# A change to a kernel

A Trainium2 kernel in raw Bass. Each change is traced through the code before it is run; then its result is given, and at the end why.

## The inputs

From the reference program:

~~~python
D_MODEL = 1024
BATCH = 1
SEQ = 256
DEPTH = 1
CHUNK = 64
Q_BLOCK = 128
HEAD_DIM = 64
N_HEADS_SB = 8
N_HEADS_FOX = 8
D_SB = N_HEADS_SB * HEAD_DIM
D_FOX = N_HEADS_FOX * HEAD_DIM
N_BRANCH = 2
IN_SIZES = (D_SB, D_SB, D_SB, D_SB,
            D_FOX, D_FOX, D_FOX, D_FOX,
            N_HEADS_FOX,
            N_BRANCH * D_MODEL)
D_IN = sum(IN_SIZES)
EPS = 1e-6
NEG_BIG = -1e30
D_MIX = D_MODEL
D_ATTN = D_MIX // 2
D_CONV = D_MIX - D_ATTN
N_HEADS = D_ATTN // HEAD_DIM
N_KV = 2
HPG = N_HEADS // N_KV
KV_DIM = N_KV * HEAD_DIM
N_MIX_GROUPS = D_MIX // HEAD_DIM
CONV_WIDTH = 3
CMP_LEN = 32
CMP_STRIDE = 16
CMP_HIDDEN = 256
SLC_LEN = 64
N_SELECT = 16
WINDOW = 512
N_BUCKETS = 32
MAX_DISTANCE = 128
N_GROUPS = 8
EXPERTS_PER_GROUP = 8
N_EXPERTS = N_GROUPS * EXPERTS_PER_GROUP
TOP_K = 2
D_EXPERT = D_MODEL // 2
MOE_BLOCK = 128
FORCED_SCORE = 1e4
N_IN = D_ATTN + 6 * KV_DIM + 3 * N_HEADS + 3 * D_CONV
_drawn_inputs = setup_inputs
def setup_inputs(seed=0):
    out = dict(first_inputs(seed))
    for name, value in second_inputs(seed + 1).items():
        if name != "x":
            out[name + "_2"] = value
    return out
def setup_inputs(seed=0):
    import zlib
    import numpy as np
    out = dict(_drawn_inputs(seed))
    spreads = {}
    factors = {'b_ada': 2.997,
     'norm_g': 5.418,
     'b_gate': 8.0,
     'b_ada_2': 3.965,
     'norm1_w_2': 5.784,
     'q_norm_w_2': 8.0,
     'k_norm_w_2': 8.0,
     'cmp_pos_k_2': 8.0,
     'cmp_pos_v_2': 3.098,
     'out_norm_w_2': 7.397,
     'norm2_w_2': 7.453,
     'b_group_2': 8.0,
     'b_expert_2': 8.0}
    for name, (base, spread) in spreads.items():
        noise = np.random.default_rng([zlib.crc32(name.encode()), seed]).standard_normal(out[name].shape)
        drawn = base * np.exp(spread * noise) if base else spread * noise
        out[name] = jnp.asarray(drawn.astype(out[name].dtype))
    for name, factor in factors.items():
        out[name] = (out[name] * factor).astype(out[name].dtype)
    return out
~~~

## The kernel

This version passes the check below. Parts that the changes do not touch are left out, as marked.

~~~python
from contextlib import ExitStack
import numpy as np
import concourse.bass as bass
from concourse import mybir
ALU = mybir.AluOpType
ACT = mybir.ActivationFunctionType
F32 = mybir.dt.float32
I32 = mybir.dt.int32
AX = mybir.AxisListType.X
P = 128
T = 256
TI = T // P
D = 1024
DC = D // P
# ... lines 15 to 17 left out
EPS = 1e-6
NEG = -1e30
QSCALE = HD ** -0.5
NCMP = (T - 32) // 16 + 1
# ... lines 22 to 25 left out
ROUNDS = MAIN + 2 * T // SLOTS // ITEMS
# ... lines 27 to 62 left out
def build(nc, t, out):
    with ExitStack() as ctx:
        def sb(name, cols, dt=F32, parts=P):
            return ctx.enter_context(nc.sbuf_tensor(name, [parts, cols], dt))
        def sem(name):
            return ctx.enter_context(nc.semaphore(name))
        ps = ctx.enter_context(nc.psum_tensor("ps", [P, 8, W5], F32))
# ... lines 70 to 77 left out
        flex = sb("flex", 4096)
        hT, zS, PT = flex[:, 0:DC * T], flex[:, 2048:2816], flex[:, 2816:3584]
# ... lines 80 to 100 left out
        ssum = sb("ssum", 24)
# ... lines 102 to 185 left out
        ST_GATES, ST_MOD2, ST_BIAS, ST_WR = (16 * n for n in (1, 2, 3, 4))
        LD_GATES, LD_MOD2, LD_BIAS, LD_CW, LD_WR = (16 * n for n in (1, 2, 10, 13, 14))
        def landed(k, fill):
            return k * (16 * GROUPS) + 16 * (fill + 1)
        ada_in = [[sem(f"ada_in{h}{k}") for k in range(4)] for h in range(2)]
        top_in = [sem(f"top_in{q}") for q in range(2)]
        h0_a, h0_v = sem("h0_a"), sem("h0_v")
        ring_in = [sem(f"ring_in{s}") for s in range(RING)]
        mring_in = [sem(f"mring_in{s}") for s in range(2 * ITEMS)]
        mring_free = sem("mring_free")
        first_in = [sem(f"first_in{j}") for j in range(3)]
        last_in = [sem(f"last_in{j}") for j in range(3)]
        second_free, third_in = sem("second_free"), sem("third_in")
        first_free, t_y, t_ye = sem("first_free"), sem("t_y"), sem("t_ye")
        (ld_id, ld_cst, ld_x, ld_rowsA, ld_rowsB, ld_rows1, ld_small, ld_grow, ld_pool, st_pool, st_out) = [
            sem(n) for n in ("ld_id", "ld_cst", "ld_x", "ld_rowsA", "ld_rowsB", "ld_rows1", "ld_small", "ld_grow",
                             "ld_pool", "st_pool", "st_out")]
        (ms_done, xn_done, xt_done, hta_done, htv_done, ab_done, mod_raw, cols_tr, c1_ok, colB_ok,
         c2_e, c2_ok, ab_ok, ab2_ok) = [
            sem(n) for n in ("ms_done", "xn_done", "xt_done", "hta_done", "htv_done", "ab_done",
                             "mod_raw", "cols_tr", "c1_ok", "colB_ok", "c2_e", "c2_ok", "ab_ok", "ab2_ok")]
        unit_done = [sem("unit_done0"), sem("unit_done1")]
        unit_free = [sem("unit_free0"), sem("unit_free1")]
        (misc_done, misc_free, mod_ok, mod2_sum, tr_done, tr_free, e_sig) = [
            sem(n) for n in ("misc_done", "misc_free", "mod_ok", "mod2_sum", "tr_done", "tr_free", "e_sig")]
        (st_half, st_z, st_zc, st_ln, st_L, st_Lm, st_c, st_w, st_pv) = [
            sem(n) for n in ("st_half", "st_z", "st_zc", "st_ln", "st_L", "st_Lm", "st_c", "st_w", "st_pv")]
        (fx_u, fx_z, fx_m, fx_p, fx_r, fx_fs, fx_sc, fx_pv) = [
            sem(n) for n in ("fx_u", "fx_z", "fx_m", "fx_p", "fx_r", "fx_fs", "fx_sc", "fx_pv")]
        names = ("f_e f_l f_lf ya_ok mg_ok x_ok sq_ok qk_ok cp_T cp_X cp_h cp_e cp_H cp_w2 cp_v cp_k cp_z cp_s "
                 "cp_x cp_p cp_n cv_w sh_in0 rb_ok pad_ok sh_in1 ld_bg bg_ok").split()
        (f_e, f_l, f_lf, ya_ok, mg_ok, x_ok, sq_ok, qk_ok, cp_T, cp_X, cp_h, cp_e, cp_H, cp_w2, cp_v, cp_k, cp_z,
         cp_s, cp_x, cp_p, cp_n, cv_w, sh_in0, rb_ok, pad_ok, sh_in1, ld_bg, bg_ok) = [sem(n) for n in names]
        (r_lg, r_s, r_e, r_A, r_rk, r_nb, r_st, r_ci, r_it, ids_ok, r_rn, r_xn) = [
            sem(n) for n in ("r_lg", "r_s", "r_e", "r_A", "r_rk", "r_nb", "r_st", "r_ci", "r_it", "ids_ok", "r_rn", "r_xn")]
        gr_sum = sem("gr_sum")
# ... lines 222 to 228 stand in the diff
        dve_ch, act_ch = sem("dve_chain"), sem("act_chain")
        def colchunk(w, c0, n=W5):
            return w[:, c0:c0 + n].rearrange("(c p) n -> p c n", p=P), (DC, n)
        w_in, w_in2 = t["w_in"][0], t["w_in_2"][0]
        ada, ada2 = t["w_ada"][0], t["w_ada_2"][0]
        ada_home = [ar(8192 * (1 - h), 8192).rearrange("p (c s n) -> p c s n", c=DC, s=2) for h in range(2)]
        chunks = []
        PROJ0, MODQ = len(chunks), 10
        proj_cols = [512, 0, 1024, 1536, 2560, 2048, 3072, 3584] + [4104 + n * W5 for n in range(4)]
        for q in range(12):
            chunks += [colchunk(w_in, proj_cols[q])] + ([colchunk(ada2, (q - 1) * W5)] if 1 <= q <= MODQ else [])
        ADAG = len(chunks)
        chunks += [colchunk(ada, n * W5) for n in (4, 5)]
        WO = len(chunks)
        for w in (t["w_o_sb"][0], t["w_o_fox"][0]):
            chunks.append((w.rearrange("(c p) n -> p c n", p=P), (4, 1024)))
        WOUT = len(chunks)
        chunks += [colchunk(t["w_out"][0], n * W5) for n in range(2)]
        KV = len(chunks)
        chunks += [colchunk(w_in2, 512), colchunk(w_in2, 1024, 280), colchunk(w_in2, 0)]
        CONV0 = len(chunks)
        chunks.append(colchunk(w_in2, 1304 + W5))
        CMP = len(chunks)
        for w in (t["cmp_k_w1_2"][0], t["cmp_v_w1_2"][0]):
            chunks.append((w.rearrange("(j p) n -> p j n", p=P), (16, 256)))
        CONV = len(chunks)
        chunks += [colchunk(w_in2, 1304 + 2 * W5), colchunk(ada2, 10 * W5), colchunk(ada2, 11 * W5),
                   colchunk(w_in2, 1304)]
        conv_chunk = (CONV0, CONV, CONV + 3)
        WO2 = len(chunks)
        chunks += [colchunk(t["w_out_2"][0], n * W5) for n in range(2)]
        NCH = len(chunks)
        def proj(q):
            return PROJ0 + (0 if q == 0 else 2 * q - 1 if q <= MODQ else MODQ + q)
        def mod2(q):
            return PROJ0 + 2 * q + 2 if q < MODQ else CONV + 1 + q - MODQ
# ... lines 265 to 289 left out
        hT3 = hT[:].rearrange("p (c t) -> p c t", c=DC)
# ... lines 291 to 317 left out
        MS, VA, RS, TM = (stat[:, k * 72:(k + 1) * 72] for k in range(4))
        SM, MX, CO = (soft[:, k * 32:(k + 1) * 32] for k in range(3))
        NRM = [(2, P), (2, P), (2, P), (12, P), (12, P), (2, 16), (16, P), (16, P), (1, P), (1, P)]
        NO = [sum(w for w, _ in NRM[:k]) for k in range(len(NRM) + 1)]
# ... lines 322 to 324 left out
        def _(sp):
# ... lines 326 to 363 left out
            def load_columns(e, expert, j, c0, c1, signal):
                q = group_of(1, 2)[0][e]
                src = w2[expert:expert + 1].rearrange("o (p r) n -> p r (o n)", p=P)[:, j, c0:c1]
                sp.dma_start(mslot(q)[:, j * D + c0:j * D + c1], src).then_inc(signal or mring_in[q], 16)
# ... lines 368 to 383 left out
            for g, e, (signal, value) in ((0, 2, (cp_p, 1)), (0, 3, (cp_p, 1)),
                                          (0, 1, read_by[NCH - 3]), (0, 0, read_by[NCH - 4]),
                                          (1, 1, read_by[NCH - 2]), (1, 2, read_by[NCH - 1]), (1, 3, (r_lg, 2))):
# ... lines 387 to 412 left out
            def pair(k, ex, last=False):
                for n in range(2 * GROUPS):
                    sp.wait_ge(mring_free, k * (2 * GROUPS) + (n - 1))
                    if last and n == 2 * GROUPS - 1:
# ... lines 417 to 419 left out
                        for j, c0, c1, signal in ((2, 0, W5, last_in[2]), (3, 0, W5, last_in[2]), (2, W5, D, half_in),
                                                  (3, W5, W5 + 256, piece_in), (3, W5 + 256, D, None)):
                            for e in range(ITEMS):
                                load_columns(e, ex[ITEMS + e], j, c0, c1, signal)
# ... lines 424 to 437 left out
            for m, (i, c0, c1) in enumerate(((slice(0, TI), 0, W5), (slice(0, TI), W5, W5 + 256),
# ... lines 439 to 443 left out
                sp.dma_start(out3[:, i, c0:c1], x3[:, i, c0:c1]).then_inc(st_out, 16)
            sp.wait_ge(st_out, 64)
        @block.tensor
        def _(pe):
# ... lines 448 to 467 left out
            def mod_product(n, bank, done):
                chunk_in(n)
                for c in range(DC):
                    j = c % 4
                    mm = pe.matmul(ps[32 * j:32 * j + 32, bank, :], c32[:, c * 32:(c + 1) * 32], cview(n)[:, c, :],
                                   start=c < 4, stop=c >= 4, skip_group_check=True)
                mm.then_inc(done, 1)
            def keep_clock(n, bank):
                for _ in range(n):
                    pe.matmul(ps[:, bank, 0:256], IDN, cst[:, 0:256], start=True, stop=True)
            def to_features(src3, i, k):
# ... lines 479 to 482 left out
                mm.then_inc(xt_done, 1)
# ... lines 484 to 508 left out
            def first_unit(u, h, between=None):
# ... lines 510 to 515 left out
                for m2 in range(2):
# ... lines 517 to 519 left out
                    for c in range(4 * h, 4 * h + 4):
                        if u == 0 and m2 == 0:
                            first_ready(c)
                        mm = pe.matmul(ps[:, FIRST_BANKS[u], m2 * 256:(m2 + 1) * 256], cview(n)[:, c, o:o + P],
                                       hT3[:, c, :], start=c == 0 and m2 == 0, stop=c == DC - 1, skip_group_check=True)
# ... lines 525 to 546 left out
            def stationary_unit(n, half, between=None, moving=hT3, kc_=DC):
# ... lines 548 to 564 left out
            def f_logits(i):
                if i == 0:
                    misc_bank()
                for c in range(DC):
                    mm = pe.matmul(ps[:, 7, i * 8:(i + 1) * 8], hT3[:, c, i * P:(i + 1) * P],
# ... lines 570 to 594 left out
            def stick_scores(m):
# ... lines 596 to 602 left out
                for first in range(2):
# ... lines 604 to 607 left out
                    mm2 = pe.matmul(Z_late[:, b1, :], k1[:, P:T], q1[:, P:T], start=first == 0, **kw)
# ... lines 609 to 642 left out
            def fox_scores(m):
# ... lines 644 to 653 left out
                for b, (k, q) in enumerate(kq):
                    pe.matmul(ps[:, 2 + b, P:384], q[:, P:T], k[:, 0:T], start=False, stop=True, **kw).then_inc(fx_z, 1)
# ... lines 656 to 679 left out
            for u in range(3, 26):
                if 3 < u < 24:
# ... lines 682 to 692 left out
                    else:
                        token_unit(hT3, half, cview(n), DC, between=between)
# ... lines 695 to 735 left out
            token_unit(hT3, 0, cview(WOUT), DC, between=lambda: pe.wait_ge(mg_ok, 4))
            chunk_in(WOUT + 1)
            token_unit(hT3, 0, cview(WOUT + 1), DC)
            token_unit(hT3, 1, cview(WOUT), DC)
            token_unit(hT3, 1, cview(WOUT + 1), DC, between=lambda: to_features(xn3, 0, 3))
            for i in range(TI):
                pe.wait_ge(hta_done, 3 + i)
                pe.wait_ge(htv_done, 3 + i)
                for k in range(3):
                    if i == 0:
                        chunk_in(KV + k)
                    token_unit(hT3, i, cview(KV + k), DC, chunks[KV + k][1][1],
# ... lines 748 to 772 left out
            def conv_input(j, c0=0, c1=DC):
# ... lines 774 to 778 left out
                for c in range(c0, c1):
                    mm = pe.matmul(ps[:, i, :], hT3[:, c, i * P:(i + 1) * P], cview(conv_chunk[k])[:, c, :], start=c == 0,
                                   stop=c == DC - 1, skip_group_check=True)
                if c1 == DC:
# ... lines 783 to 787 left out
            def attn_scores(w):
# ... lines 789 to 794 left out
                for g, (q, k) in enumerate(qk):
                    pe.matmul(ps[:, 2 + g, P:384], q[:, P:T], k[:, 0:T], start=False, stop=True,
# ... lines 797 to 880 left out
                            mm = pe.matmul(ps[:, 7, o:o + 32], qkT3[:, m, i * P:(i + 1) * P], kcT, start=True, stop=True)
                    mm.then_inc(cp_z, 1)
                if w == 9:
                    pe.wait_ge(tr_free, c_tr)
                    for i in range(TI):
                        for g in range(2):
                            mm = pe.matmul(ps[:, 5 + i, g * 256:(g + 1) * 256], PcT4[:, i, g, :], Vbd3[:, g, :],
                                           start=False, stop=False, skip_group_check=True)
                    mm.then_inc(cp_p, 1)
            def mixed_features(half, i):
                pe.wait_ge(xn_done, 5 + 2 * half + i)
                for c in range(4):
                    mm = pe.transpose(ps[:, (5, 2)[half] + i, c * P:(c + 1) * P],
                                      xn3[:, i, (4 * half + c) * P:(4 * half + c + 1) * P], IDN)
                mm.then_inc(xt_done, 1)
            conv_input(5, 0, 7)
            for i in range(TI):
                mixed_features(0, i)
            conv_input(5, 7, DC)
            pe.wait_ge(hta_done, 5)
            banks = []
            for n in range(2):
                chunk_in(WO2 + n)
                banks.append(unit_bank())
                for c in range(4):
                    pe.matmul(ps[:, banks[n], :], hT3[:, c, 0:P], cview(WO2 + n)[:, c, :], start=c == 0, stop=False,
                              skip_group_check=True)
                    if n == 1 and c == 3:
                        for i in range(TI):
                            mixed_features(1, i)
            pe.wait_ge(hta_done, 6)
            for n in range(2):
                for c in range(4, DC):
                    mm = pe.matmul(ps[:, banks[n], :], hT3[:, c, 0:P], cview(WO2 + n)[:, c, :], start=False,
                                   stop=c == DC - 1, skip_group_check=True)
                mm.then_inc(unit_done[banks[n]], 1)
# ... lines 917 to 929 stand in the diff
                return mm
            pe.wait_ge(htv_done, 5)
            pe.wait_ge(hta_done, 7)
            x_features(0, 0)
            token_unit(hT3, 1, cview(WO2), DC)
# ... lines 935 to 953 stand in the diff
            pe.matmul(ps[:, 7, RK:RK + 64], cc(C_LT), A3[:, 0, :], start=True, stop=True)
            pe.matmul(ps[:, 7, RK + 64:RK + P], cc(C_ONE), A3[:, 0, :], start=True, stop=False)
            pe.wait_ge(hx_a, 4)
            pe.wait_ge(x_ok, 8)
            for k in range(2):
                pe.wait_ge(mod2_sum, MODQ + k + 1)
                mm = pe.matmul(ps[:, 2 - k, :], cc(C_ONE), mod2b[k][:], start=True, stop=True)
            mm.then_inc(gr_sum, 1)
            keep_clock(6, 0)
            pe.wait_ge(r_A, 2)
            pe.matmul(ps[:, 7, RK + 64:RK + P], cc(C_LT), A3[:, 1, :], start=False, stop=True).then_inc(r_rk, 1)
            keep_clock(1, 0)
            def expert_counts():
                for i in range(TI):
                    mm = pe.matmul(ps[0:64, 3, CNT:CNT + 1], A3[:, i, :], cst[:, C_ONE:C_ONE + 1], start=i == 0, stop=i == 1)
                mm.then_inc(r_rk, 1)
            def block_starts():
                pe.wait_ge(r_nb, 1)
                pe.matmul(ps[:, 3, 0:64], nb128[0:64, :], cst[0:64, C_LT:C_LT + 64], start=True, stop=True)
                pe.matmul(ps[:, 3, 64:65], nb128[0:64, :], cst[0:64, C_ONE:C_ONE + 1], start=True, stop=True)
                pe.matmul(ps[0:64, 3, 65:66], cst[0:64, C_LE:C_LE + 64], nb128[0:64, 0:1], start=True,
                          stop=True).then_inc(r_st, 1)
            def block_experts():
                pe.wait_ge(r_ci, 1)
                pe.matmul(ps[0:1, 3, 66:82], cst[0:64, C_ONE:C_ONE + 1], cmpi[0:64, 0:16], start=True,
                          stop=True).then_inc(r_it, 1)
            def last_outputs(it, slots, fill, k):
                def part(j, c0, c1, bank):
                    for e in range(ITEMS):
                        mm = pe.matmul(ps[32 * e:32 * e + 32, bank, 0:c1 - c0],
                                       actT3[:, j, 32 * e:32 * e + 32], mslot(slots[e])[:, j * D + c0:j * D + c1],
                                       start=j == 0, stop=j == 3, skip_group_check=True)
                    return mm
                def combine(c0, c1, banks):
                    for i in range(TI):
                        mm = pe.matmul(ps[:, banks[i], 0:c1 - c0], wc3[:, i, :], ye[:, c0:c1], start=True, stop=True)
                        if i == 1 or c1 == D:
# ... lines 991 to 1015 left out
            def round_(k, half, first=False, last=False, second=False):
                it = k * 2 + half
                pe.wait_ge(m_sel, it + 1)
                def gather(c0, c1):
                    for c in range(c0, c1):
# ... lines 1021 to 1026 left out
                for g in range(2):
# ... lines 1028 to 1039 left out
                    for c in range(DC):
# ... lines 1041 to 1043 left out
                        if g == 0 and c % 4 == 0:
                            pe.wait_ge(m_xa, it * 2 + (1 + c // 4))
                            pe.wait_ge(m_xv, it * 2 + (1 + c // 4))
# ... lines 1047 to 1103 left out
        def _(act):
            n_ch = [0]
            def link(ins):
                n_ch[0] += 1
                ins.then_inc(act_ch, 1)
                act.wait_ge(act_ch, n_ch[0])
# ... lines 1110 to 1113 left out
            def squares(out_, src, width, acc_):
                act.activation(out_, src, ACT.Square, scale=width ** -0.5, accum_out=acc_).then_inc(ms_done, 1)
                n_ms[0] += 1
            def to_hT(a, i, k, bank=(2, 5)):
                act.wait_ge(xt_done, k)
                for c in range(4):
                    dst, src = hT3[:, c, i * P:(i + 1) * P], ps[:, bank[i], c * P:(c + 1) * P]
                    if a is None:
                        ins = act.copy(dst, src)
# ... lines 1123 to 1128 left out
            for i in range(TI):
                squares(xn3[:, i, :], x3[:, i, :], D, ssum[:, i:i + 1])
            def first_features(h):
                act.wait_ge(ab_ok, h + 1)
                act.wait_ge(xt_done, 2)
                for c in range(4 * h, 4 * h + 4):
                    act.activation(hT3[:, c, 0:P], ps[:, 2 + h, (c % 4) * P:(c % 4 + 1) * P], ACT.Identity,
# ... lines 1136 to 1143 left out
            def unit_copy(u):
# ... lines 1145 to 1147 left out
                if q in (0, 4):
                    ins = act.copy(kT[q // 4][:, half * W5:(half + 1) * W5], src)
                elif q in (1, 5):
                    ins = act.mul(qT[q // 4][:, half * W5:(half + 1) * W5], src, QSCALE)
                else:
                    ins = act.copy(v3[q // 4][:, half, :], src)
                ins.then_inc(unit_free[u % 2], 1)
            def block_squares(i, n):
                act.wait_ge(x_ok, 2 * i + n + 1)
                if n_ms[0] > 2:
                    act.wait_ge(ms_done, n_ms[0])
                o = 4 + 4 * i + 2 * n
                squares(JA, x3[:, i, n * W5:(n + 1) * W5], D, ssum[:, o:o + 1])
                squares(JB, xn3[:, i, n * W5:(n + 1) * W5], D, ssum[:, o + 1:o + 2])
# ... lines 1162 to 1184 left out
            def p_copy(b, pv_need):
# ... lines 1186 to 1188 left out
                act.copy(zb(PT, b), ps[:, 4, 0:384]).then_inc(tr_free, 1)
# ... lines 1190 to 1196 left out
            for u in range(26):
# ... lines 1198 to 1202 left out
                if u < 24:
# ... lines 1204 to 1206 left out
                    elif q in (3, 7):
# ... lines 1208 to 1211 left out
                        act.copy(Zt[:, (u % 2) * W5:(u % 2 + 1) * W5], ps[:, u % 2, :]).then_inc(unit_free[u % 2], 1)
# ... lines 1213 to 1244 left out
            for i in range(TI):
                for k in range(3):
# ... lines 1247 to 1249 left out
                    if k == 0:
                        s4 = src[:, 0:256].rearrange("p (kv g d) -> p kv g d", kv=2, g=2)
                        for a in range(2):
                            for kv in range(2):
                                act.copy(kvd6[:, i, kv, :, a, :], s4[:, kv, :, :])
                        act.copy(vS4[:, 0, i, :], src[:, 384:512]).then_inc(cp_v, 1)
                        act.copy(QK4[:, i, 8:10, :], src[:, 256:384].rearrange("p (h d) -> p h d", h=2)) \
# ... lines 1257 to 1259 left out
                    elif k == 1:
                        act.copy(vS4[:, 1, i, :], src[:, 128:256])
                        act.copy(QK4[:, i, 10:12, :], src[:, 0:128].rearrange("p (h d) -> p h d", h=2))
                        act.activation(G3[:, i * 24:(i + 1) * 24], src[:, 256:280], ACT.Exp, scale=-1.0) \
                            .then_inc(unit_free[u % 2], 1)
                    else:
                        for g in range(2):
                            ins = act.copy(QK4[:, i, g:8:2, :],
# ... lines 1268 to 1283 left out
            def conv_copy(i):
                u = 42 + i
                unit_wait(u)
                act.copy(cu3[:, i, :], ps[:, u % 2, :]).then_inc(unit_free[u % 2], 1)
# ... lines 1288 to 1295 left out
            for w in range(10):
# ... lines 1297 to 1312 left out
                if w == 2:
                    act.wait_ge(tr_done, trs[0] + 1)
                    act.wait_ge(pad_ok, 4)
                    for c in range(2):
                        act.copy(HTk3[:, c, :], ps[:, 4, c * 64:c * 64 + 32])
                        for r in range(4):
                            ins = act.copy(HTv5[:, c, :, r, 0:16],
                                           ps[:, 4, c * 64 + 32:(c + 1) * 64].rearrange("p (g n) -> p g n", g=2))
                    ins.then_inc(tr_free, 1)
                    trs[0] += 1
                if w == 4:
                    act.wait_ge(tr_done, trs[0] + 1)
                    act.wait_ge(pad_ok, 5)
                    for g in range(2):
                        half = slice(64 * g, 64 * g + 64)
                        ins = act.activation(kcT[half, 16 * g:16 * g + 16], ps[half, 4, 0:16], ACT.Copy,
                                             scale=colB[half, 113:114])
                    ins.then_inc(tr_free, 1)
                    trs[0] += 1
                if w == 7:
                    act.wait_ge(tr_done, trs[0] + 1)
                    act.copy(PcT, ps[:, 4, :]).then_inc(tr_free, 1)
                    trs[0] += 1
            conv_squares(0)
            act.wait_ge(cp_p, 1)
            for i in range(TI):
                act.activation(att_sq[:, i * W5:(i + 1) * W5], ps[:, 5 + i, :], ACT.Square,
                               scale=HD ** -0.5).then_inc(sq_ok, 1)
            act.wait_ge(xt_done, 5)
            for c in range(4):
                ins = act.activation(hT3[:, c, 0:P], ps[:, 5, c * P:(c + 1) * P], ACT.Copy, scale=colB[:, 72 + c:73 + c])
            ins.then_inc(hta_done, 1)
            conv_squares(1)
            for i in range(TI):
                act.wait_ge(xt_done, 7 + i)
                for c in range(4, DC):
# ... lines 1349 to 1358 stand in the diff
                               x3[:, i, :].rearrange("p (q c) -> p c q", c=DC), ACT.Copy,
                               scale=RS[:, NO[8 + i]:NO[8 + i] + 1]).then_inc(r_xn, 1)
            for i in range(TI):
                for n in range(2):
                    act.wait_ge(x_ok, 4 + 2 * i + n + 1)
# ... lines 1364 to 1370 stand in the diff
                        x_columns(1, 0)
                    elif n == 1:
                        x_columns(0, 0)
            normed(1)
            for i in range(TI):
                act.wait_ge(r_s, i + 1)
                act.activation(rG[:, 8 * i:8 * i + 8], rG[:, 8 * i:8 * i + 8], ACT.Exp)
                act.activation(rt[:, 8 + i:9 + i], rt[:, 6 + i:7 + i], ACT.Exp).then_inc(r_e, 1)
            def round_(it):
                for h in range(2):
                    act.wait_ge(m_d, it * 2 + (h + 1))
                    for c in range(4 * h, 4 * h + 2):
                        ins = act.activation(xe3[:, c, :], ps[:, 4 + 2 * h, (c % 2) * P:(c % 2 + 1) * P], ACT.Identity,
                                             scale=ab[:, 32 + c:33 + c], bias=ab[:, 40 + c:41 + c])
                    ins.then_inc(m_xa, 1)
                act.wait_ge(mring_free, it * GROUPS + 1)
                act.activation(hE, ps[:, 0, :], ACT.Exp, scale=-1.0).then_inc(m_e, 1)
                act.wait_ge(m_at, it + 1)
                act.copy(actT, ps[:, 6, :]).then_inc(m_atc, 1)
            with act.Fori(0, MAIN) as it:
                round_(it)
            act.wait_ge(ids_ok, 1)
            n_over = act.value_load(ids[0:1, 16:17], min_val=0, max_val=16)
            with act.If(n_over > 0):
                with act.Fori(MAIN, ROUNDS) as it:
                    round_(it)
        @block.vector
        def _(dve):
            n_ch = [0]
            def link(ins):
                n_ch[0] += 1
                ins.then_inc(dve_ch, 1)
                dve.wait_ge(dve_ch, n_ch[0])
            def bc(ap, n):
                return bass.AP(tensor=ap.tensor, offset=ap.offset, ap=list(ap.ap) + [[0, n]])
            norm_k = [0]
            def root(mean, scale=1.0):
                (w, parts), o = NRM[norm_k[0]], NO[norm_k[0]]
                norm_k[0] += 1
                v, r, tm = (a[0:parts, o:o + w] for a in (VA, RS, TM))
                if mean is not None:
                    link(dve.tensor_scalar(v, mean, scale, EPS, ALU.mult, ALU.add))
                link(dve.tensor_scalar(tm.bitcast(I32), v.bitcast(I32), 1, None, ALU.logical_shift_right))
                link(dve.tensor_scalar(r.bitcast(I32), tm.bitcast(I32), -1.0, float(0x5f3759df), ALU.mult, ALU.add))
                for _ in range(3):
                    link(dve.scalar_tensor_tensor(tm, r, -0.5, r, ALU.mult, ALU.mult))
                    link(dve.tensor_tensor(tm, tm, v, ALU.mult))
                    link(dve.scalar_tensor_tensor(r, tm, 1.5, r, ALU.add, ALU.mult))
                return r
            def to_hT(a, i, k, bank=(3, 6)):
                dve.wait_ge(xt_done, k)
                for c in range(4, DC):
                    dst, src = hT3[:, c, i * P:(i + 1) * P], ps[:, bank[i], (c - 4) * P:(c - 3) * P]
# ... lines 1424 to 1433 left out
            dve.wait_ge(ms_done, 2)
            r = root(ssum[:, 0:2])
            for i in range(TI):
                dve.tensor_scalar(xn3[:, i, :], x3[:, i, :], r[:, i:i + 1], None, ALU.mult).then_inc(xn_done, 1)
            def first_features(h):
# ... lines 1439 to 1447 left out
                dve.wait_ge(xt_done, 2)
                for c in range(o, o + 4):
                    dve.tensor_scalar(hT3[:, c, P:T], ps[:, 5 + h, (c % 4) * P:(c % 4 + 1) * P], ab[:, c:c + 1],
# ... lines 1451 to 1641 left out
            for i in range(TI):
# ... lines 1643 to 1649 left out
                k, o = norm_k[0], NO[norm_k[0]]
                dve.wait_ge(ms_done, 2 + 4 * i + 4)
                q = 4 + 4 * i
                link(dve.tensor_tensor(MS[:, o:o + 2], ssum[:, q:q + 2], ssum[:, q + 2:q + 4], ALU.add))
                link(dve.tensor_scalar(VA[:, o:o + 1], MS[:, o:o + 1], EPS, None, ALU.add))
                link(dve.reciprocal(TM[:, o:o + 1], VA[:, o:o + 1]))
                link(dve.tensor_tensor(TM[:, o + 1:o + 2], MS[:, o + 1:o + 2], TM[:, o:o + 1], ALU.mult))
                link(dve.tensor_scalar(VA[:, o + 1:o + 2], TM[:, o + 1:o + 2], EPS, None, ALU.add))
                r = root(None)
# ... lines 1659 to 1661 left out
            dve.wait_ge(ld_pool, LD_MOD2)
# ... lines 1663 to 1666 left out
            def qk_norm(i):
                dve.wait_ge(sq_ok, i + 1)
                o = NO[norm_k[0]]
                link(dve.tensor_reduce(MS[:, o:o + 12], xn3[:, i, 0:768].rearrange("p (h d) -> p h d", d=HD), AX, ALU.add))
                r = root(MS[:, o:o + 12])
# ... lines 1672 to 1693 left out
            dve.wait_ge(ld_pool, LD_BIAS)
            for w in range(10):
# ... lines 1696 to 1718 left out
                if w == 3:
# ... lines 1720 to 1726 left out
                    o = NO[norm_k[0]]
                    link(dve.tensor_reduce(MS[0:16, o:o + 2], HE[0:16, 0:P].rearrange("p (g d) -> p g d", g=2), AX, ALU.add))
                    r = root(MS[0:16, o:o + 2], 1.0 / HD)
# ... lines 1730 to 1752 left out
                    link(dve.tensor_scalar(c16, c16, 1e-30, None, ALU.max))
                    link(dve.reciprocal(c16, c16))
                    link(dve.tensor_tensor(c16, c16, G3[:, 0:48:3], ALU.mult))
                    dve.tensor_tensor(Pf, Pf, bc(c16, 16), ALU.mult).then_inc(cp_n, 1)
            for half in (0, 1):
                dve.wait_ge(sq_ok, 6 if half else 5)
                o = NO[norm_k[0]]
                sq = flex[:, 2048 + half * D:3072 + half * D]
                link(dve.tensor_reduce(MS[:, o:o + 16], sq.rearrange("p (h d) -> p h d", d=HD), AX, ALU.add))
                r = root(MS[:, o:o + 16])
                for i in range(TI):
                    dst = xn3[:, i, half * W5:(half + 1) * W5].rearrange("p (h d) -> p h d", d=HD)
                    src = dst if half else ps[:, 5 + i, :].rearrange("p (h d) -> p h d", d=HD)
                    place = 1 - i if half else i
                    dve.tensor_tensor(dst, src, bc(r[:, place * H:(place + 1) * H], HD), ALU.mult).then_inc(xn_done, 1)
                if half == 0:
                    dve.wait_ge(xt_done, 6)
                    for c in range(4):
                        ins = dve.tensor_scalar(hT3[:, c, P:T], ps[:, 6, c * P:(c + 1) * P], colB[:, 72 + c:73 + c], None,
                                                ALU.mult)
                    ins.then_inc(htv_done, 1)
                    conv_value(1)
            for part_ in range(2):
                mod2_part(11, part_)
            L3 = rL.rearrange("p (i n) -> p i n", i=2)
            E3 = rE.rearrange("p (i e) -> p i e", i=2)
            E4 = rE.rearrange("p (i g e) -> p i g e", i=2, g=8)
            A3 = rA.rearrange("p (i e) -> p i e", i=2)
            O1 = rO1.rearrange("p (i e) -> p i e", i=2)
            O2 = rO2.rearrange("p (i e) -> p i e", i=2)
            P3 = rP.rearrange("p (i e) -> p i e", i=2)
            W3 = rW.rearrange("p (i e) -> p i e", i=2)
            G2 = rG[:, 0:16].rearrange("p (i g) -> p i g", i=2)
            PG = rG[:, 32:48].rearrange("p (i g) -> p i g", i=2)
            T3 = rT.rearrange("p (i e) -> p i e", i=2)
            RK, CNT = 256, 384
# ... lines 1789 to 1800 stand in the diff
                l, e, t_ = L3[:, i, :], E3[:, i, :], T3[:, i, :]
                col = lambda k: rt[:, k + i:k + i + 1]
                dve.wait_ge(r_lg, i + 1)
                link(dve.scalar_tensor_tensor(l, ps[:, (7, 4)[i], 0:72], r, br[:, 0:72], ALU.mult, ALU.add))
                link(dve.tensor_reduce(col(0), l[:, 0:8], AX, ALU.max))
                link(dve.scalar_tensor_tensor(PG[:, i, :], l[:, 0:8], col(0), desc8, ALU.is_equal, ALU.mult))
                link(dve.tensor_reduce(col(30), PG[:, i, :], AX, ALU.max))
                link(dve.tensor_scalar(PG[:, i, :], PG[:, i, :], col(30), NEG, ALU.is_lt, ALU.mult))
                link(dve.tensor_tensor(E4[:, i], l[:, 8:72].rearrange("p (g e) -> p g e", g=8), bc(PG[:, i, :], 8), ALU.add))
                link(dve.tensor_reduce(col(2), e, AX, ALU.max))
                link(dve.scalar_tensor_tensor(t_, e, col(2), desc64, ALU.is_equal, ALU.mult))
                link(dve.tensor_reduce(col(32), t_, AX, ALU.max))
                link(dve.tensor_scalar(O1[:, i, :], t_, col(32), None, ALU.is_equal))
                link(dve.scalar_tensor_tensor(e, O1[:, i, :], -3e30, e, ALU.mult, ALU.add))
                link(dve.tensor_reduce(col(4), e, AX, ALU.max))
                link(dve.scalar_tensor_tensor(t_, e, col(4), desc64, ALU.is_equal, ALU.mult))
                link(dve.tensor_reduce(col(34), t_, AX, ALU.max))
                dve.scalar_tensor_tensor(A3[:, i, :], t_, col(34), O1[:, i, :], ALU.is_equal, ALU.add).then_inc(r_A, 1)
                dve.tensor_tensor(G2[:, i, :], l[:, 0:8], bc(rt[:, i:i + 1], 8)[:, 0, :], ALU.subtract)
                dve.tensor_scalar(O2[:, i, :], t_, col(34), None, ALU.is_equal)
                dve.tensor_tensor(col(6), col(4), col(2), ALU.subtract).then_inc(r_s, 1)
            def two_weights():
                dve.wait_ge(r_e, 2)
                link(dve.tensor_reduce(rt[:, 10:12], G2, AX, ALU.add))
                link(dve.tensor_scalar(rt[:, 12:14], rt[:, 8:10], 1.0, None, ALU.add))
                link(dve.tensor_tensor(rt[:, 10:12], rt[:, 10:12], rt[:, 12:14], ALU.mult))
                link(dve.reciprocal(rt[:, 14:16], rt[:, 10:12]))
                link(dve.tensor_tensor(rt[:, 16:18], rt[:, 14:16], rt[:, 8:10], ALU.mult))
                for i in range(TI):
                    ins = dve.tensor_scalar(W3[:, i, :], O1[:, i, :], rt[:, 14 + i:15 + i], None, ALU.mult)
                link(ins)
                for i in range(TI):
                    ins = dve.scalar_tensor_tensor(W3[:, i, :], O2[:, i, :], rt[:, 16 + i:17 + i], W3[:, i, :],
                                                   ALU.mult, ALU.add)
                link(ins)
            dve.wait_ge(wsum_done, 1)
            link(dve.tensor_tensor(br[:, 0:72], br[:, 0:72], ps[:, 7, 144:216], ALU.add))
            residual(48, D, 0, 0, True)
# ... lines 1839 to 1852 stand in the diff
            link(dve.scalar_tensor_tensor(rP, ps[:, 7, RK:RK + P], 1.0, rA, ALU.add, ALU.mult))
            sel4 = sel.rearrange("p (i e s) -> p i e s", i=TI, e=ITEMS)
            wsel4 = wsel.rearrange("p (i e s) -> p i e s", i=TI, e=ITEMS)
            place = cst[:, C_IOTA + 1:C_IOTA + 1 + SLOTS]
            place4 = bass.AP(tensor=place.tensor, offset=place.offset, ap=[place.ap[0], [0, TI], [0, ITEMS], [1, SLOTS]])
            def of_round(a3, it):
                return bc(a3[:, :, bass.ds(it * ITEMS, ITEMS)], SLOTS)
            def select(it):
                dve.tensor_tensor(sel4, of_round(P3, it), place4, ALU.is_equal).then_inc(m_sel, 1)
            def select_weights(it):
                dve.wait_ge(m_sel, it + 1)
                dve.tensor_tensor(wsel4, sel4, of_round(W3, it), ALU.mult).then_inc(m_wsel, 1)
            def further_blocks():
                dve.wait_ge(r_rk, 2)
                link(dve.tensor_copy(rt[0:64, 20:21], ps[0:64, 3, CNT:CNT + 1]))
                link(dve.tensor_scalar(rt[0:64, 22:30], cst[0:64, C_THR:C_THR + 8], rt[0:64, 20:21], None, ALU.is_lt))
                link(dve.tensor_reduce(rt[0:64, 21:22], rt[0:64, 22:30], AX, ALU.add))
                dve.tensor_scalar(nb128[0:64, :], cst[0:64, C_ONE:C_ONE + P], rt[0:64, 21:22], None,
                                  ALU.mult).then_inc(r_nb, 1)
            e32 = T3[:, 0, :]
            def block_ends():
                dve.wait_ge(r_st, 1)
                link(dve.tensor_scalar(e32, desc64, -float(SLOTS), float(SLOTS * NE), ALU.mult, ALU.add))
                link(dve.scalar_tensor_tensor(T3[:, 1, :], ps[:, 3, 0:64], float(SLOTS), e32, ALU.mult, ALU.subtract))
                link(dve.tensor_scalar(T3[:, 1, :], T3[:, 1, :], float(SLOTS * (NE - 1)), None, ALU.add))
                link(dve.tensor_copy(rt[0:64, 20:21], ps[0:64, 3, 65:66]))
                dve.tensor_scalar(cmpi[0:64, 0:16], cst[0:64, C_IOTA:C_IOTA + 16], rt[0:64, 20:21], None,
                                  ALU.is_ge).then_inc(r_ci, 1)
            def block_ids():
                dve.wait_ge(r_it, 1)
                link(dve.tensor_scalar(ids[0:1, 0:16], ps[0:1, 3, 66:82], float(NE - 1), None, ALU.min))
                dve.tensor_copy(ids[0:1, 16:17], ps[0:1, 3, 64:65]).then_inc(ids_ok, 1)
            LINKS = 6
            iota = cc(C_IOTA)
            p1, p2 = ([rQ[:, 2 * k + i:2 * k + i + 1] for i in range(TI)] for k in range(2))
            def further_places():
# ... lines 1889 to 1913 left out
            def round_(it, first=False, last=False, further=None):
# ... lines 1915 to 1919 left out
                for h in range(2):
# ... lines 1921 to 1924 left out
                    ins.then_inc(m_xv, 1)
# ... lines 1926 to 1939 left out
                if further is not None:
                    n = [0]
                    def link_o(ins):
                        n[0] += 1
                        ins.then_inc(o_ch, 1)
                        dve.wait_ge(o_ch, further * O_LINKS + n[0])
# ... lines 1946 to 1953 left out
                if last:
                    def scaled(c0, c1, bank, ready, value, done):
                        dve.wait_ge(ready, value)
                        dve.tensor_tensor(ye[:, c0:c1], ps[:, bank, 0:c1 - c0],
                                          grow[:, 2 * D + c0:2 * D + c1], ALU.mult).then_inc(done, 1)
                    def added(i, c0, c1, bank, value):
                        dve.wait_ge(m_cb, it * 4 + value)
                        a_ = x3[:, i, c0:c1]
                        return dve.tensor_tensor(a_, a_, ps[:, bank, 0:c1 - c0], ALU.add)
                    c1, c2 = W5, W5 + 256
                    scaled(0, c1, 2, t_y, 1, t_ye)
                    added(0, 0, c1, 7, 1)
                    link_(added(1, 0, c1, 6, 1))
                    scaled(c1, c2, 3, t_y, 2, t_ye)
                    scaled(c2, D, 0, mring_free, it * GROUPS + 3, m_ye)
                    added(0, c1, c2, 4, 2)
                    link_(added(1, c1, c2, 5, 2))
# ... lines 1971 to 2005 left out
        def _(pool):
# ... lines 2007 to 2044 left out
            for m in range(H // 2):
# ... lines 2046 to 2051 left out
                elif m == 2:
                    pool.wait_ge(st_pool, ST_GATES)
                    pool.dma_start(FB, bass.AP(tensor=f_dram.tensor, offset=f_dram.offset,
                                               ap=[[0, P], [1, H * 2 * P]])).then_inc(ld_pool, 16)
            pool.wait_ge(ld_pool, LD_GATES)
# ... lines 2057 to 2066 left out
            pool.dma_start(mod2c[:, 24:40].rearrange("p (v c) -> p v c", v=2),
                           m_dram.rearrange("o (v p c) -> p (o v) c", v=2, p=P)).then_inc(ld_pool, 16)
# ... lines 2069 to 2073 left out
            pool.wait_ge(ld_pool, LD_MOD2)
            for q in range(0, P, BROWS):
                pool.dma_start(B[q:q + BROWS], bass.AP(tensor=bias_dram.tensor, offset=P - 1 - q,
                                                       ap=[[H * BM - 1, BROWS], [BM, H], [1, BW]])).then_inc(ld_pool, 16)
# ... lines 2078 to 2091 left out
            pool.wait_ge(ld_pool, LD_BIAS)
            for k in range(3):
                pool.dma_start(cw[:, k * W5:(k + 1) * W5], rows(t["conv_w_2"], k * W5, W5)).then_inc(ld_pool, 16)
            pool.wait_ge(ld_pool, LD_CW)
# ... lines 2096 to 2109 left out
            pool.dma_start(wrs3, wr_dram.rearrange("(c p) n -> p c n", p=P)).then_inc(ld_pool, 16)
# ... lines 2111 to 2114 left out
def kernel(**inputs):
# ... lines 2116 to 2121 left out
    arrays["b_gate_columns"] = _np.ascontiguousarray(arrays.pop("b_gate").reshape(2 * DC, P).T)
# ... lines 2123 to 2126 left out
    out = nc.dram_tensor("out_0_dram", (1, T, D), F32, kind="ExternalOutput").ap()
# ... lines 2128 to 2130 left out
~~~

## The check

Each version is built for the chip and then run in the instruction-level simulator with its race detector on. The run must end, and the outputs must be finite and agree with the reference within bounds. A version can fail by a data race, a semaphore race, a deadlock, NaN or inf, wrong values, a read of memory that it has not written, or a refusal by the build. The simulator fills memory that was never written with NaN and refuses most reads of bytes that still belong to an earlier tile. The race detector takes semaphore waits and drains, with what follows from them, as order. Queue order serves between TensorE's matmuls and transposes, except in the row-tile case below; on another engine it does not order a compute instruction's write after an earlier compute instruction's read, whatever the distance. It also counts as data races, when nothing orders them, two engines on one PSUM bank and 32-partition quadrant, reads included; two matmuls from different row tiles of one tiling mode into one bank and quadrant; and two Pool instructions in which different Q7 cores both read or both write the same 16 partitions, the cores being counted from each operand's start partition. A wait on an engine's compute instruction covers its earlier compute instructions. Most reads of SBUF or PSUM bytes last written under another tensor's name are refused, padding included.

## Change 1, to the kernel above

~~~diff
--- before.py
+++ after.py
@@ -222,7 +222,7 @@
         half_in, piece_in = sem("half_in"), sem("piece_in")
         st_cm = sem("st_cm")
         ws_ok, wsum_done = sem("ws_ok"), sem("wsum_done")
-        hx_a, hx_v, o_ch, m_xa, m_xv = [sem(n) for n in ("hx_a", "hx_v", "o_ch", "m_xa", "m_xv")]
+        hx_a, o_ch, m_xa, m_xv = [sem(n) for n in ("hx_a", "o_ch", "m_xa", "m_xv")]
         (m_sel, m_wsel, m_d, m_xe, m_e, m_a, m_at, m_atc, m_ye, m_cb, m_cbf, m_wt, m_wc, m_ch) = [
             sem(n) for n in ("m_sel", "m_wsel", "m_d", "m_xe", "m_e", "m_a", "m_at", "m_atc", "m_ye", "m_cb", "m_cbf",
                              "m_wt", "m_wc", "m_ch")]
@@ -917,13 +917,11 @@
             def x_features(i, n):
                 pe.wait_ge(x_ok, 4 + 2 * i + n + 1)
                 for c in range(4):
-                    bank = 3 if i == n == 1 and c >= 2 else (2, 5)[i] + n
-                    mm = pe.transpose(ps[:, bank, c * P:(c + 1) * P],
+                    mm = pe.transpose(ps[:, (2, 5)[i] + n, c * P:(c + 1) * P],
                                       x3[:, i, (4 * n + c) * P:(4 * n + c + 1) * P], IDN)
                 mm.then_inc(xt_done, 1)
-            def logits(i, n, value_a, value_v):
-                pe.wait_ge(hx_a, value_a)
-                pe.wait_ge(hx_v, value_v)
+            def logits(i, n, copies):
+                pe.wait_ge(hx_a, copies)
                 for c in range(4 * n, 4 * n + 4):
                     mm = pe.matmul(ps[:, (7, 4)[i], 0:72], hT3[:, c, i * P:(i + 1) * P],
                                    wrs[:, c * 72:(c + 1) * 72], start=c == 0, stop=c == DC - 1, skip_group_check=True)
@@ -935,19 +933,20 @@
             x_features(0, 1)
             b = unit_bank()
             for c in range(DC):
+                if c == 3:
+                    pe.wait_ge(ld_pool, LD_WR)
+                    logits(0, 0, 1)
+                    logits(0, 1, 2).then_inc(r_lg, 1)
                 if c == 4:
-                    pe.wait_ge(ld_pool, LD_WR)
-                    logits(0, 0, 1, 0)
-                    logits(0, 1, 2, 0).then_inc(r_lg, 1)
                     x_features(1, 0)
                 mm = pe.matmul(ps[:, b, :], hT3[:, c, P:T], cview(WO2 + 1)[:, c, :], start=c == 0,
                                stop=c == DC - 1, skip_group_check=True)
             mm.then_inc(unit_done[b], 1)
-            logits(1, 0, 3, 0)
+            logits(1, 0, 3)
             pe.wait_ge(unit_free[0], 26)
             keep_clock(2, 0)
             x_features(1, 1)
-            logits(1, 1, 4, 1).then_inc(r_lg, 1)
+            logits(1, 1, 4).then_inc(r_lg, 1)
             A3 = rA.rearrange("p (i e) -> p i e", i=TI)
             RK, CNT = 256, 384
             pe.wait_ge(r_A, 1)
@@ -1349,10 +1348,10 @@
                     ins = act.activation(hT3[:, c, i * P:(i + 1) * P], ps[:, 2 + i, (c - 4) * P:(c - 3) * P], ACT.Copy,
                                          scale=colB[:, 72 + c:73 + c])
                 ins.then_inc(hta_done, 1)
-            def x_columns(i, n, c1=4):
+            def x_columns(i, n):
                 act.wait_ge(xt_done, 9 + 2 * i + n)
-                act.copy(hT3[:, 4 * n:4 * n + c1, i * P:(i + 1) * P],
-                         ps[:, (2, 5)[i] + n, 0:c1 * P].rearrange("p (c t) -> p c t", c=c1)).then_inc(hx_a, 1)
+                act.copy(hT3[:, 4 * n:4 * n + 4, i * P:(i + 1) * P],
+                         ps[:, (2, 5)[i] + n, :].rearrange("p (c t) -> p c t", c=4)).then_inc(hx_a, 1)
             def normed(i):
                 act.wait_ge(r_rn, i + 1)
                 act.activation(xn3[:, i, :].rearrange("p (c q) -> p c q", c=DC),
@@ -1364,7 +1363,7 @@
                     act.wait_ge(ms_done, n_ms[0])
                     squares(U[:, 0:W5], x3[:, i, n * W5:(n + 1) * W5], D, ssum[:, 12 + 2 * i + n:13 + 2 * i + n])
                     if i == n == 1:
-                        x_columns(1, 1, 2)
+                        x_columns(1, 1)
                     elif i == 1:
                         x_columns(0, 1)
                         normed(0)
@@ -1789,12 +1788,15 @@
             desc8, desc64 = cst[:, C_D8:C_D8 + 8], cst[:, C_D64:C_D64 + 64]
             def rb(ap, n):
                 return bass.AP(tensor=ap.tensor, offset=ap.offset, ap=[ap.ap[0], [0, 2], [1, n]])
+            def stream_half(i):
+                dve.wait_ge(ms_done, 10 + 2 * i + 1)
+                o, q = NO[norm_k[0]], 12 + 2 * i
+                link(dve.tensor_scalar(MS[:, o:o + 1], ssum[:, q:q + 1], EPS, None, ALU.add))
             def stream_factor(i):
                 dve.wait_ge(ms_done, 10 + 2 * i + 2)
-                o = NO[norm_k[0]]
-                q = 12 + 2 * i
-                link(dve.tensor_tensor(MS[:, o:o + 1], ssum[:, q:q + 1], ssum[:, q + 1:q + 2], ALU.add))
-                r = root(MS[:, o:o + 1])
+                o, q = NO[norm_k[0]], 12 + 2 * i
+                link(dve.tensor_tensor(VA[:, o:o + 1], MS[:, o:o + 1], ssum[:, q + 1:q + 2], ALU.add))
+                r = root(None)
                 dve.tensor_copy(rt[:, 60 + i:61 + i], r).then_inc(r_rn, 1)
                 return r
             def two_experts(i, r):
@@ -1839,14 +1841,14 @@
             dve.wait_ge(x_ok, 5)
             residual(49, D, 0, 1, True)
             dve.wait_ge(x_ok, 6)
+            stream_half(0)
             r0 = stream_factor(0)
             residual(50, D, 1, 0, True)
             dve.wait_ge(x_ok, 7)
             two_experts(0, r0)
+            stream_half(1)
             residual(51, D, 1, 1, True)
             dve.wait_ge(x_ok, 8)
-            dve.wait_ge(xt_done, 12)
-            dve.tensor_copy(hT3[:, 6:8, P:T], ps[:, 3, 256:512].rearrange("p (c t) -> p c t", c=2)).then_inc(hx_v, 1)
             r1 = stream_factor(1)
             two_experts(1, r1)
             dve.wait_ge(r_rk, 1)
~~~

### Trace

1. The hunks, in order.
 - Semaphores: `hx_v` leaves the list of names.
 - PE `x_features`: the (1,1) call puts all four transposes in bank (2,5)[1]+1 = 6, where c = 2, 3 went to bank 3. `logits` waits on `hx_a` alone.
 - PE unit loop: the `LD_WR` wait and logits(0,·) move from c == 4 to c == 3; `x_features(1, 0)` stays at c == 4. logits(1,·) keep copies 3 and 4.
 - ACT `x_columns`: always four chunks, 512 PSUM columns into hT3.
 - ACT loop: `x_columns(1, 1)` is whole.
 - DVE: new `stream_half` writes MS; `stream_factor` writes VA and calls `root(None)`.
 - DVE sequence: two `stream_half` calls are added; the `xt_done` 12 wait and the DVE copy from bank 3 to hT3[:, 6:8, P:T] go.

2. Is `hx_v` still needed by a printed line? Its wait was in `logits`, its increment in the removed copy, and both are gone together. `hx_a, o_ch, m_xa, m_xv` unpacks four names from four strings. Some lines are left out, and none printed names `hx_v`.

3. Who fills all of hT3 before logits read it? The ACT loop, in issue order: (i,n) = (0,0) squares only; (0,1) `x_columns(0, 0)`; (1,0) `x_columns(0, 1)`, `normed(0)`, `x_columns(1, 0)`; (1,1) `x_columns(1, 1)`. So `hx_a` reaches 1, 2, 3, 4 for (0,0), (0,1), (1,0), (1,1). The waits in `logits` are 1, 2, 3, 4 for the same pairs. logits(1,1) reads chunks 4 to 7 of hT3[:, c, P:T], and `x_columns(1, 1)` writes `hT3[:, 4:8, P:T]`. Chunks 6 and 7, once DVE's, come under copy 4.

4. Are the transposes complete when that copy reads? `x_columns(1, 1)` waits for xt_done 9+2+1 = 12. The four calls (0,0), (0,1), (1,0), (1,1) bring it to 9, 10, 11, 12, with one increment per call on the last transpose. All four blocks, 4 x 128 = 512 fp32, fill the 2 KiB of bank 6 exactly. The slice `ps[:, 6, :]` regrouped as (4, 128) has the shape of hT3[:, 4:8, P:T]; ScalarE may read PSUM and write SBUF, so the operands are legal.

5. Could bank 6's upper half still be in use when c = 2, 3 land? The last printed earlier users are `mixed_features(0, 1)` (half 0, i 1: bank 5+1 = 6) and the DVE copies from `ps[:, 6, ...]` that end with `htv_done`. PE has `pe.wait_ge(htv_done, 5)` before `x_features(0, 0)`. The DVE normalising read and ACT's `att_sq` square of ps[:, 6] precede those: the first makes xn_done, on which `mixed_features` waits; the square's sq_ok was awaited by DVE before it. c = 0, 1 already write this bank here, and a bank collision counts per bank and quadrant, so no new pair of engines arises.

6. Who next writes bank 6, with ACT now its only reader for x? The rounds gather into banks 4 to 7. Before `gr_sum`, PE runs `pe.wait_ge(hx_a, 4)`, and logits(1,1) waited on it too; the rounds follow in PE order. Bank 3 loses a DVE reader. Its remaining reader is `x_columns(0, 1)`, covered by hx_a 2 well before `expert_counts` writes bank 3.

7. Does logits(0) at c == 3 race or break an accumulation? The order becomes c = 0, 1, 2 into bank b, then 16 matmuls into bank 7, c = 3, `x_features(1, 0)`, c = 4 to 7. logits start with `start=c == 0` in bank 7, whose zero region is that bank only (the Trainium skill, PSUM). Bank b's bits survive. DVE's read of `ps[:, 7, 144:216]` comes before residual(48), hence before x_ok 5; `x_columns(0, 0)` sits after ACT's wait for x_ok 6, and logits wait for its increment. The read is ordered before the write.

8. Does any hT3 overwrite meet an unread column? `x_columns(0, ·)` write columns 0:P, and xt_done 9 and 10 come from transposes issued after both half-0 WO2 units. `x_columns(1, 0)` writes chunks 0:4 of P:T; its xt_done 11 is issued at c == 4, after the unit's matmuls c = 0 to 3 read them. The Trainium skill's TensorE page has MATMULs start and complete in program order, so those reads are finished. `x_columns(1, 1)` overwrites chunks 4:8 after xt_done 12, issued behind the whole unit and logits(1,0). Had x_features moved to c == 3, chunk 3 would have been lost; it did not move.

9. Can the earlier wait close a cycle? At c == 3 PE wants hx_a 2. ACT needs x_ok 7 for that, from residual(50), whose product is `token_unit(hT3, 1, cview(WO2), DC)`, already issued. DVE reaches residual(50) after `stream_factor(0)`, which wants ms_done 12: squares (0,0) and (0,1), needing x_ok 5 and 6. ACT also needs xt_done 10, issued before the loop. Nothing there depends on unit 51's c = 3. DVE's `two_experts(0, r0)` then waits for r_lg 1, which logits(0,1) gives, and PE goes on.

10. Are the new ms_done values right? Two initial squares and 2 x 2 x 2 block squares make 10. The stream squares make 11, 12, 13, 14. `stream_half(0)` waits for 11, `stream_half(1)` for 13, the factors for 12 and 14. ACT waits for its own count before each square, so 13 can only mean square (1,0), which wrote ssum[:, 14]. That square waits for x_ok 7, given by residual(50), ahead of `stream_half(1)` in DVE order; DVE cannot wait on itself here.

11. Does the index hold between half and factor? norm_k is 8 after one, two, two, one and two roots (NRM entries 0 to 7). `stream_half(0)` and the factor both use NO[8] = 64; `root` raises norm_k to 9, so `stream_half(1)` uses 65. `two_experts` calls no root. The body of residual(51) is left out. `normed` reads RS at NO[8+i], which still agrees. ssum indices 12 to 15 fit 24 columns.

12. Is the arithmetic the same? MS = a + EPS, then VA = MS + b, where a, b are the half means scaled by 1/D. The old form was (a + b)*1.0 + EPS. `root(None)` skips only `tensor_scalar(v, mean, scale, EPS, ...)`, and v is that VA column: EPS is counted once. Both new writes are in `link`, so each read follows a wait. DVE takes two links where it took two before.

13. Did the removed `dve.wait_ge(xt_done, 12)` order something else? Up to `two_experts(1, r1)`, DVE touches only MS, VA, RS, TM, ssum and rt columns, which no transpose reads. There it waits for r_lg 2, produced by logits(1,1), after all transposes and copy 4. Later DVE writes to selection buffers or x3 are behind that. DVE's read of bank 4 there is away from ACT's bank 6, and by then copy 4 is complete.

14. Weighing: no fault was found. The riskiest new access is ACT's full read of bank 6 into hT3[:, 6:8, P:T] in place of DVE's copy; `act.wait_ge(xt_done, 9 + 2 * i + n)` closes its source and `pe.wait_ge(hx_a, copies)` with copies 4 closes its consumer. The residual doubt lies in the lines left out, such as an unseen `hx_v`. The forecast is a pass.

Verdict before the run: it passes the check (chance of passing: 93 in 100).

### Result

The version passed the check.

## Why change 1 passed

A near version failed with a data race:

~~~text
RaceCondition: Single-core race (core 0)
WRITE(flex) without proper synchronization with prior op READ(flex) which is PE instruction #1095, but this WRITE is only synchronized with PE instructions through #1094.
Prior Instruction I-1995 :  PE Matmult out=[dt.float32@ps_set+512:[[4096, 128], [1, 512]]] in=[dt.float32@ring_set+13824:[[16384, 128], [1, 512]], dt.float32@flex_set+896:[[4096, 128], [1, 128]]] start_tensor_calc=False stop_tensor_calc=False tile_size=(128, 128) tile_position=(0, 0) 
Current Instruction I-3781 : ACT TensorCopy wait:S[xt_done]>=11 out=[dt.float32@flex_set+128:[[4096, 128], [256, 4], [1, 128]]] in=[dt.float32@ps_set+2560:[[4096, 128], [1, 512]]]  update:S[hx_a]++1
~~~

From that version to this one:

~~~diff
--- before.py
+++ after.py
@@ -938,4 +938,5 @@
                     logits(0, 0, 1)
                     logits(0, 1, 2).then_inc(r_lg, 1)
+                if c == 4:
                     x_features(1, 0)
                 mm = pe.matmul(ps[:, b, :], hT3[:, c, P:T], cview(WO2 + 1)[:, c, :], start=c == 0,
~~~

The place most open to breaking is chunk 3 of hT3's second token block. The unit's matmul at c == 3 reads `hT3[:, c, P:T]`, and `x_columns(1, 0)` later overwrites chunks 0 to 3 of those columns. Its only guard is xt_done 11, raised by the last transpose of `x_features(1, 0)`. That wait covers PE instructions up to that transpose only, so the transposes must come after the c == 3 matmul.

The change moves logits(0, ·) to c == 3 but keeps `x_features(1, 0)` under `if c == 4:`, so matmuls 0 to 3 are all covered.

The near version lacks that line, and the transposes precede the c == 3 matmul. The message fits: PE #1095 (I-1995) reads flex at 896 = 3 * 256 + 128, chunk 3; ACT I-3781 waits xt_done>=11 and writes four chunks from 128, ordered only through #1094.

The deciding rule is stated by the check: semaphore waits are order, and a wait on an engine's compute instruction covers its earlier compute instructions. The Trainium skill's TensorE page agrees that MATMULs start and complete in program order. The other new path also closes: full bank 6 is read after xt_done 12, and logits(1, 1) waits for hx_a 4.

On a chip. No chip run of this version is shown, and a pass in the simulator leaves that open.

The trace in hindsight. The forecast was right. Step 8 decided it, naming both the pair and the misplacement that the near run reports. Step 7 is false in "then 16 matmuls into bank 7": `range(4 * n, 4 * n + 4)` gives 4 per call, so two calls issue 8. Its order and its conclusion are unaffected. Step 6, "the rounds gather into banks 4 to 7", rests partly on left-out lines; the printed ACT reads show banks 4 and 6. Step 11 noted that the body of residual(51) is not printed. The pass settles the doubt about an unseen `hx_v`, and that the earlier hx_a 2 wait causes no deadlock in the simulator.

To carry over. When logits or transposes are moved inside a unit's chunk loop, list the chunks that the signalled copy overwrites and check that the matmul reading the last of them is issued before the signalling transpose.
